# A change to a kernel

A Trainium2 kernel in raw Bass for eight cores. Each change is traced through the code before it is run; then its result is given, and at the end why.

## The inputs

From the reference program:

~~~python
D_MODEL = 4096
BATCH = 1
SEQ = 256
DEPTH = 2
CHUNK = 64
N_META = 16
EPS = 1e-6
NEG_INF = -1e30
A_HEADS = 32
A_KV_HEADS = 4
HEAD_DIM = 64
A_WIDTH = A_HEADS * HEAD_DIM
KV_WIDTH = A_KV_HEADS * HEAD_DIM
WINDOW = 128
WINDOW_CHUNKS = WINDOW // CHUNK
POOL_WINDOWS = (2, 4, 8, 16)
B_GROUPS = len(POOL_WINDOWS)
B_WIDTH = D_MODEL - A_WIDTH
B_GROUP_WIDTH = B_WIDTH // B_GROUPS
C_WIDTH = D_MODEL
CONV_WIDTH = 31
REL_BUCKETS = 32
REL_MAX_DIST = 128
N_EVEN = (DEPTH + 1) // 2
N_ODD = DEPTH // 2
AB_IN = A_WIDTH + 2 * KV_WIDTH + A_WIDTH + B_WIDTH + B_WIDTH
AB_SPLITS = (A_WIDTH, A_WIDTH + KV_WIDTH, A_WIDTH + 2 * KV_WIDTH,
             2 * A_WIDTH + 2 * KV_WIDTH, 2 * A_WIDTH + 2 * KV_WIDTH + B_WIDTH)
C_IN = 3 * C_WIDTH
kernel_name = "hybrid_swa_pool_conformer_trunk"
_drawn_inputs = setup_inputs
def setup_inputs(seed: int = 0) -> dict:
    key = jax.random.key(seed)
    ks = jax.random.split(key, 20)
    f32 = jnp.float32
    nrm = lambda k, shape, s: jax.random.normal(k, shape, f32) * s
    return {
        "x": nrm(ks[0], (BATCH, SEQ, D_MODEL), 1.0),
        "meta_tokens": nrm(ks[1], (N_META, D_MODEL), 1.0),
        "norm_g": 1.0 + nrm(ks[2], (DEPTH, D_MODEL), 0.02),
        "final_norm_g": 1.0 + nrm(ks[3], (D_MODEL,), 0.02),
        "rel_bias": nrm(ks[4], (REL_BUCKETS, A_HEADS), 0.5),
        "w_in_ab": nrm(ks[5], (N_EVEN, D_MODEL, AB_IN), D_MODEL ** -0.5),
        "attn_sinks": nrm(ks[6], (N_EVEN, A_HEADS), 0.5),
        "w_pool": nrm(ks[7], (N_EVEN, B_GROUPS, B_GROUP_WIDTH, B_GROUP_WIDTH), B_GROUP_WIDTH ** -0.5),
        "pool_scale": 1.0 + nrm(ks[8], (N_EVEN, B_WIDTH), 0.05),
        "w_out_ab": nrm(ks[9], (N_EVEN, A_WIDTH + B_WIDTH, D_MODEL), (A_WIDTH + B_WIDTH) ** -0.5),
        "w_in_c": nrm(ks[10], (N_ODD, D_MODEL, C_IN), D_MODEL ** -0.5),
        "dw_w": nrm(ks[11], (N_ODD, CONV_WIDTH, C_WIDTH), CONV_WIDTH ** -0.5),
        "dw_b": nrm(ks[12], (N_ODD, C_WIDTH), 0.02),
        "ln_g": 1.0 + nrm(ks[13], (N_ODD, C_WIDTH), 0.02),
        "ln_b": nrm(ks[14], (N_ODD, C_WIDTH), 0.02),
        "w_out_c": nrm(ks[15], (N_ODD, C_WIDTH, D_MODEL), C_WIDTH ** -0.5),
    }
def setup_inputs(seed=0):
    import zlib
    import numpy as np
    out = dict(_drawn_inputs(seed))
    spreads = {}
    factors = {'norm_g': 3.877,
     'final_norm_g': 8.048,
     'attn_sinks': 64.0,
     'pool_scale': 3.112,
     'dw_b': 4.754,
     'ln_g': 38.569,
     'ln_b': 37.122}
    for name, (base, spread) in spreads.items():
        noise = np.random.default_rng([zlib.crc32(name.encode()), seed]).standard_normal(out[name].shape)
        drawn = base * np.exp(spread * noise) if base else spread * noise
        out[name] = __import__('jax').numpy.asarray(drawn.astype(out[name].dtype))
    for name, factor in factors.items():
        out[name] = (out[name] * factor).astype(out[name].dtype)
    return out
~~~

## The kernel

This version passes the check below. Parts that the changes do not touch are left out, as marked.

~~~python
from contextlib import ExitStack
import math
import numpy as np
import concourse.bass as bass
from concourse import mybir
F32 = mybir.dt.float32
ALU = mybir.AluOpType
ACT = mybir.ActivationFunctionType
AX = mybir.AxisListType
P = 128
D = 4096
KB = D // P
CORES = 8
META, SEQ, CHUNK = 16, 256, 64
OUT = SEQ // CORES
OWN = 2 * OUT
LEAD = 16
HEADS, KV, HD = 32, 4, 64
SCALE = HD ** -0.5
TAPS = 31
POOL_W = (2, 4, 8, 16)
EPS = 1e-6
NEG = -1e30
BUCKETS = 32
SEG = (160, 32, META)
SEG_AT = (0, 160, 192)
KEYS = sum(SEG)
OWN_AT = SEG[0] - OWN
HN0 = OWN_AT - LEAD
HN = LEAD + OWN
OH_AT = (0, SEG[0] + OWN - 1, SEG[0] + SEG[1] + 2 * (OWN - 1))
OHS = KEYS + 3 * (OWN - 1)
PAIRS = HEADS // 2
BIAS_KEYS = 32
BIAS_BANKS = math.ceil(KEYS / BIAS_KEYS)
BGROUP = P // BUCKETS
ROUNDS = 4
RPAIRS = PAIRS // ROUNDS
RING = 12
CH = 2048
STRIP = 512
UNITS = [("q", 2, 16), ("kv", 1, 8), ("u", 2, 16), ("ga", 2, 16), ("pool", 2, 2), ("gb", 2, 16), ("out0", 4, 16),
         ("glu", 8, 16), ("gc", 2, 32), ("out1", 2, 32)]
NCH = {_n: _w for _n, _k, _w in UNITS}
CHUNKS = sum(_k * _w for _n, _k, _w in UNITS)
COLS = {}
NCOL = 0
for _n, _k in (("g0", KB), ("mask", KEYS), ("inv", 4 * OWN), ("sink", PAIRS), ("g1", KB), ("lng", KB), ("lnb", KB),
               ("dwb", KB), ("pscale", KB // 2), ("dww", KB * TAPS)):
    COLS[_n] = NCOL
    NCOL += _k
EARLY = COLS["g1"]
MATS = ("ident", "same_own", "own_to_out", "same_out")
KV_AFTER = (("q", 0, 12), ("q", 1, 0), ("q", 1, 4), ("q", 1, 8), ("q", 1, 12), ("u", 0, 0), ("u", 0, 4), ("u", 0, 7))
def streamed():
    order = []
    for name, k, n in UNITS:
        for i in range(k):
            for j in range(n if name != "kv" else 0):
                order.append((name, i, j))
                if (name, i, j) in KV_AFTER:
                    order.append(("kv", 0, KV_AFTER.index((name, i, j))))
    return order
PLACE = {chunk: c for c, chunk in enumerate(streamed())}
def place(name, k, j):
    return PLACE[name, k, j]
ROW = 4
SINGLE = 4
def transfers():
    out, c = [], 0
    while c < CHUNKS:
        n = 1 if c + ROW > CHUNKS - SINGLE else ROW
        out.append((c, n))
        c += n
    return out
LANDED = {}
_count = [0] * RING
for _c, _n in transfers():
    _count[_c % RING] += 16
    LANDED.update({_c + _i: (_c % RING, _count[_c % RING]) for _i in range(_n)})
def end(name, k):
    return place(name, k, NCH[name] - 1) + 1
def build(nc, wstream, xt, cols_in, oh_in, relb_in, mats_in, gf_in, out):
    with ExitStack() as ctx:
        def sb(name, shape):
            return ctx.enter_context(nc.sbuf_tensor(name, shape, F32))
        def sem(name):
            return ctx.enter_context(nc.semaphore(name))
# ... lines 89 to 94 left out
        h = sb("h", [P, 4, STRIP])
        own_store = sb("own", [P, KB * HN])
        hown = own_store[:, :].rearrange("p (k t) -> p k t", k=KB)
        h1T = own_store[:, 0:KB * OWN].rearrange("p (k t) -> p k t", k=KB)
        pa = sb("pool_sum_a", [P, 8, HN])
        pb = sb("pool_sum_b", [P, 8, HN])
# ... lines 101 to 111 left out
        lg = sb("logits", [P, RPAIRS, KEYS])
        pt = sb("probs_t", [P, 2, STRIP])
        sga = q_store
        small = sb("small", [P, 8, RPAIRS])
# ... lines 116 to 127 left out
        def carve(n, start=None):
            nonlocal at
            at = at if start is None else start
            at += n
            assert at <= 10752
            return work[:, at - n:at]
        xT = carve(KB * KEYS, 0).rearrange("p (k t) -> p k t", k=KB)
        sq = carve(2 * 4 * KEYS).rearrange("p (s k t) -> p s k t", s=2, k=4)
        sq_sum = carve(8 * KEYS).rearrange("p (g t) -> p g t", g=8)
        ya = carve(2 * STRIP, 0).rearrange("p (n c) -> p n c", n=2)
# ... lines 138 to 142 left out
        dT = carve(2 * STRIP).rearrange("p (n b c) -> p n b c", n=2, b=4)
        yb = carve(2 * STRIP).rearrange("p (n c) -> p n c", n=2)
# ... lines 145 to 152 left out
        ps = ctx.enter_context(nc.psum_tensor("ps", [P, 8, STRIP], F32))
        def col(name, i=0, n=1):
            return cols[:, COLS[name] + i:COLS[name] + i + n]
        def mat(name):
            return mats[:, MATS.index(name), :]
        def blocks(name, k0, n, t):
            return col(name, k0, n).unsqueeze(2).broadcast_to([P, n, t])
        raw_full = [sem(f"raw_full{s}") for s in range(RING)]
        chunks_used = sem("chunks_used")
# ... lines 162 to 184 left out
        q_copied = sem("q_copied")
        q_turned = sem("q_turned")
        qT_ready = sem("qT_ready")
        kT_ready = sem("kT_ready")
        v_ready = sem("v_ready")
        s_done = sem("scores_done")
        s_out = sem("scores_out")
# ... lines 192 to 195 left out
        pt_ready = sem("probs_t_ready")
        pv_done = sem("pv_done")
        ya_out = sem("attention_out")
        d_copied = sem("pooled_u_copied")
        d_turned = sem("pooled_u_turned")
        dT_ready = sem("pooled_u_t_ready")
        gate_a = sem("gate_a_ready")
        gate_b = sem("gate_b_ready")
        ya_ready = sem("ya_ready")
        yb_ready = sem("yb_ready")
        y_turned = sem("y_turned")
# ... lines 207 to 236 left out
        def _(sp):
            for g in range(8):
                sp.dma_start(xT[:, 4 * g:4 * g + 4, :], xt[:, 4 * g:4 * g + 4, :]).then_inc(x_loaded[g], 16)
            for c, n in transfers():
                if c + n > RING:
                    sp.wait_ge(chunks_used, c + n - RING)
                sp.dma_start(raw[:, c % RING:c % RING + n, :].rearrange("p n w -> p (n w)"),
                             wstream[:, c:c + n, :].rearrange("p n w -> p (n w)")).then_inc(raw_full[c % RING], 16)
            for m in range(2):
                sp.wait_ge(out_ready[m], 1)
                sp.dma_start(out[:, m, :], gf[:, m, :]).then_inc(out_done, 16)
            sp.wait_ge(out_done, 32)
        @block.gpsimd
        def _(pool):
            nc.gpsimd.memset(relb[:, :, :], 0.0).then_inc(relb_clear, 1)
            nc.gpsimd.memset(ones[:, :], 1.0).then_inc(ones_set, 1)
        @block.tensor
        def _(pe):
            def landed(c):
                slot, count = LANDED[c]
                pe.wait_ge(raw_full[slot], count)
            def unit(name, k, bank, stationary, free=None, hooks=(), ready=(), onto=None):
                hooks, ready = dict(hooks), dict(ready)
                n = NCH[name]
                strips = 4 if n == KB else 2
                rows = P // strips
                per = CH // (STRIP * strips)
                k_blocks = n * per
                for j in range(n):
                    for task in hooks.get(j, ()):
                        task()
                    if j == 0 and free:
                        pe.wait_ge(*free)
                    if j == 0 and onto is not None:
                        nc.tensor.matmul(ps[:, bank, :], mat("ident"), onto, start=True, stop=False)
                    if j in ready:
                        pe.wait_ge(*ready[j])
                    c = place(name, k, j)
                    landed(c)
                    for kk in range(per):
                        kb = per * j + kk
                        for s in range(strips):
                            w = raw[:, c % RING, STRIP * (strips * kk + s):STRIP * (strips * kk + s + 1)]
                            mm = nc.tensor.matmul(ps[rows * s:rows * s + rows, bank, :], stationary(kb, s), w,
                                                  start=kb == 0 and onto is None, stop=kb == k_blocks - 1)
                    mm.then_inc(chunks_used, 1)
            def input_squares():
                pe.wait_ge(ones_set, 1)
                for g in range(8):
                    pe.wait_ge(sq_added, g + 1)
                    mm = nc.tensor.matmul(ps[:, 4, 0:KEYS], ones[:, :], sq_sum[:, g, :], start=g == 0, stop=g == 7)
                mm.then_inc(sq_summed, 1)
                pe.wait_ge(mats_in_s, 16)
                for kb in range(KB):
                    rows, at_ = slice(64 * (kb // 4 % 2), 64 * (kb // 4 % 2) + 64), P * (kb % 4)
                    mm = nc.tensor.matmul(ps[rows, kb // 8, at_:at_ + P], xT[:, kb, OWN_AT:OWN_AT + OWN],
                                          mat("ident"), start=True, stop=True)
                mm.then_inc(h_turned0, 1)
            def bias_product(t):
                def task():
                    pe.wait_ge(tables_in, 16 * (1 + BGROUP))
                    if t >= 3:
                        pe.wait_ge(bias_out, t - 2)
                    for k in range(BIAS_KEYS * t, min(BIAS_KEYS * t + BIAS_KEYS, KEYS), BGROUP):
                        s = max(i for i in range(3) if k >= SEG_AT[i])
                        o = OH_AT[s] + SEG[s] - 1 - (k - SEG_AT[s])
                        at_ = PAIRS * (k - BIAS_KEYS * t)
                        for half in range(2):
                            mm = nc.tensor.matmul(ps[64 * half:64 * half + 64, 5 + t % 3, at_:at_ + BGROUP * PAIRS],
                                                  oh[:, o:o + OWN], relb[:, half, :], start=True, stop=True)
                    mm.then_inc(bias_mm, 1)
                return task
            def turn(bank, src, done, *waits):
                def task():
                    for s, n in waits:
                        pe.wait_ge(s, n)
                    for b in range(4):
                        tr = nc.tensor.transpose(ps[:, bank, P * b:P * b + P], src[:, P * b:P * b + P], mat("ident"))
                    tr.then_inc(done, 1)
                return task
            def scores(r, *waits):
                def task():
                    pe.wait_ge(qT_ready, r // 2 + 1)
                    for s, n in waits:
                        pe.wait_ge(s, n)
                    for par in range(2):
                        rows = slice(64 * par, 64 * par + 64)
                        for b in range(2):
                            for half in range(2):
                                mm = nc.tensor.matmul(
                                    ps[64 * half:64 * half + 64, 4 + par, KEYS * b:KEYS * b + KEYS],
                                    qT[rows, r // 2, 2 * (r % 2) + b, OWN * half:OWN * half + OWN],
                                    kT[rows, 2 * (r // 2) + half, :], start=True, stop=True)
                    mm.then_inc(s_done, 1)
                return task
            def probs_turn(r, *waits):
                def task():
                    pe.wait_ge(exp_done, r + 1)
                    for s, n in waits:
                        pe.wait_ge(s, n)
                    for e in range(RPAIRS):
                        nc.tensor.transpose(ps[:, 6, P * e:P * e + P], lg[:, e, 0:P], mat("ident"))
                        tr = nc.tensor.transpose(ps[0:KEYS - P, 7, P * e:P * e + P], lg[:, e, P:KEYS], mat("ident"))
                    tr.then_inc(p_turned, 1)
                return task
            def weighted_values(r):
                def task():
                    pe.wait_ge(pt_ready, r + 1)
                    pe.wait_ge(s_out, r + 1)
                    for e in range(RPAIRS):
                        par, b = e // 2, e % 2
                        for half in range(2):
                            o = ps[64 * half:64 * half + 64, 4, HD * (2 * b + par):HD * (2 * b + par) + HD]
                            lhs = slice(P * e + OWN * half, P * e + OWN * half + OWN)
                            kv = slice(HD * (2 * (r // 2) + half), HD * (2 * (r // 2) + half) + HD)
                            nc.tensor.matmul(o, pt[:, 0, lhs], v[:, 0, kv], start=True, stop=False)
                            mm = nc.tensor.matmul(o, pt[0:KEYS - P, 1, lhs], v[0:KEYS - P, 1, kv],
                                                  start=False, stop=True)
                    mm.then_inc(pv_done, 1)
                return task
            def keys_values(j):
                def task():
                    if j == 0:
                        pe.wait_ge(win_ready, KB)
                        pe.wait_ge(bias_out, BIAS_BANKS)
                    c = place("kv", 0, j)
                    landed(c)
                    for kk in range(4):
                        kb = 4 * j + kk
                        w = raw[:, c % RING, STRIP * kk:STRIP * kk + STRIP]
                        first, last = kb == 0, kb == KB - 1
                        for b in range(2):
                            nc.tensor.matmul(ps[:, 4 + b, 0:KEYS], w[:, P * b:P * b + P], xT[:, kb, :],
                                             start=first, stop=last)
                        nc.tensor.matmul(ps[:, 6, 0:KV * HD], xT[:, kb, 0:P], w[:, KV * HD:], start=first, stop=last)
                        mm = nc.tensor.matmul(ps[0:KEYS - P, 7, 0:KV * HD], xT[:, kb, P:KEYS], w[:, KV * HD:],
                                              start=first, stop=last)
                    mm.then_inc(chunks_used, 1)
                return task
            def hidden_sums():
                pe.wait_ge(h_squared, 4)
                nc.tensor.matmul(ps[:, 4, 0:4], mat("same_own"), ssq[:, :], start=True, stop=True)
                nc.tensor.matmul(ps[:, 4, 4:8], mat("own_to_out"), ssq[:, :], start=True, stop=True)\
                    .then_inc(rms1_mm, 1)
            def channel_sums(src, bank, ready, n, done):
                def task():
                    pe.wait_ge(ready, n)
                    for kb in range(KB):
                        mm = nc.tensor.matmul(ps[:, bank, 0:OUT], ones[:, :], src[:, kb, :],
                                              start=kb == 0, stop=kb == KB - 1)
                    mm.then_inc(done, 1)
                return task
            def spread_gain():
                pe.wait_ge(gf_in_s, 16)
                pe.wait_ge(centred, 1)
                pe.wait_ge(var_ready, 3)
                for m in range(2):
                    mm = nc.tensor.matmul(ps[:, 4 + m, :], gf_rows[:, 0:P],
                                          gf_rows[:, P + STRIP * m:P + STRIP * m + STRIP], start=True, stop=True)
                mm.then_inc(gf_mm, 1)
            input_squares()
            def own(kb, s):
                return hown[:, kb, LEAD:HN]
            def kv_hooks(name, k):
                return {j + 1: [keys_values(i)] for i, (n, m, j) in enumerate(KV_AFTER) if (n, m) == (name, k)}
            unit("q", 0, 0, own, free=(h_in, 1), ready={j: (hn_ready, 2 * j + 2) for j in range(16)},
                 hooks=kv_hooks("q", 0) | {1 + 3 * t // 2: [bias_product(t)] for t in range(BIAS_BANKS)})
            unit("q", 1, 1, own, free=(h_in, 2), hooks=kv_hooks("q", 1) | {
                2: [turn(2, q[:, 0, :], q_turned, (q_copied, 1), (h_in, 3))]})
            unit("u", 0, 2, lambda kb, s: hp0[:, s, kb, :], free=(qT_ready, 1), ready={0: (pooled, 8)},
                 hooks=kv_hooks("u", 0) | {
                10: [turn(6, q[:, 1, :], q_turned, (q_copied, 2), (v_ready, 1)), scores(0, (kT_ready, 1))],
                15: [probs_turn(0, (qT_ready, 2))]})
            unit("u", 1, 3, lambda kb, s: hp1[:, s, kb, :], free=(h_in, 4), ready={0: (pooled, 16)}, hooks={
                1: [weighted_values(0)], 3: [scores(1, (ya_out, 1))], 8: [probs_turn(1, (pt_ready, 1))],
                11: [weighted_values(1)], 13: [turn(5, d[:, 0, :], d_turned, (d_copied, 1), (s_out, 2))]})
            unit("ga", 0, 0, own, hooks={
                2: [scores(2, (ya_out, 2), (dT_ready, 1))], 7: [probs_turn(2, (pt_ready, 2))],
                10: [weighted_values(2)], 12: [turn(5, d[:, 1, :], d_turned, (d_copied, 2), (s_out, 3))]})
            unit("ga", 1, 1, own, hooks={
                2: [scores(3, (ya_out, 3), (dT_ready, 2))], 7: [probs_turn(3, (pt_ready, 3))],
                10: [weighted_values(3)]})
            for n in range(2):
                unit("pool", n, 2 + n, lambda kb, s: dT[:, n, kb, OWN * s:OWN * s + OWN], free=(d_copied, n + 1))
            unit("gb", 0, 0, own, free=(gate_a, 1), hooks={
                4: [turn(6, ya[:, 0, :], y_turned, (ya_ready, 1), (pt_ready, 4))],
                8: [turn(7, ya[:, 1, :], y_turned, (ya_ready, 2))]})
            unit("gb", 1, 1, own, free=(gate_a, 2), hooks={
                6: [turn(4, yb[:, 0, :], y_turned, (yb_ready, 1), (ya_out, 4))]})
            for n in range(4):
                unit("out0", n, (2 + n) % 4, lambda kb, s: yT[:, kb, :],
                     free=((yb_ready, 1), (yb_ready, 2), (gate_b, 1), (gate_b, 2))[n],
                     ready={0: (yT_ready, 3), 12: (yT_ready, 4)} if n == 0 else (),
                     hooks={4: [turn(5, yb[:, 1, :], y_turned, (yb_ready, 2))] if n == 0 else
                            [turn(6 + (n - 1) % 2, h[:, n - 1, :], h_turned, (h_ready, n),
                                  (yT_ready if n < 3 else h1T_ready, (1, 2, 1)[n - 1]))]})
            def h1(kb, s):
                return h1T[:, kb, :]
            for n in range(4):
                hooks_v = {4: [turn(5, u[:, (n - 1) % 2, :], u_turned, (u_ready, n),
                                    (uT_ready, n - 1) if n > 1 else (yT_ready, 4))]} if n else \
                    {2: [hidden_sums], 4: [turn(7, h[:, 3, :], h_turned, (h_ready, 4), (h1T_ready, 2))]}
                unit("glu", 2 * n, (2 + 2 * n) % 4, h1, free=(h_ready, 1 + 2 * n) if n < 2 else (u_ready, n - 1),
                     hooks=hooks_v, ready={0: (h1T_ready, 3), 12: (h1T_ready, 4)} if n == 0 else ())
                unit("glu", 2 * n + 1, (3 + 2 * n) % 4, h1,
                     free=(h_ready, 2 + 2 * n) if n < 2 else (sig_done, n - 1))
            def h1_out(kb, s):
                return h1T[:, kb, OWN - OUT:OWN]
            unit("gc", 0, 2, h1_out, free=(u_ready, 3), hooks={
                3: [turn(5, u[:, 1, :], u_turned, (u_ready, 4), (uT_ready, 3))],
                16: [channel_sums(y, 4, conv_done, 4, ln_mean_mm)],
                24: [channel_sums(sqc, 5, ln_squared, 1, ln_var_mm)]})
            unit("gc", 1, 3, h1_out, free=(sig_done, 3), hooks={
                6: [turn(6, sgc[:, 0, :], c_turned, (gate_c, 1))], 12: [spread_gain]})
            def yc(kb, s):
                return ycT[:, kb, :]
            pe.wait_ge(h1q_ready, 1)
            unit("out1", 0, 0, yc, free=(u_ready, 4), onto=h1q[:, 0, :], ready={0: (yc_ready, 1), 16: (yc_ready, 2)}, hooks={
                4: [turn(7, sgc[:, 1, :], c_turned, (gate_c, 2))]})
            unit("out1", 1, 1, yc, free=(sig_done, 4), onto=h1q[:, 1, :])
            pe.wait_ge(h2_squared, 2)
            pe.wait_ge(gf_ready, 1)
# ... lines 459 to 461 left out
        def _(dve):
            steps = 0
            def after(ins):
                nonlocal steps
                steps += 1
                ins.then_inc(dve_step, 1)
                return steps
            def variance(src, r):
                nc.vector.tensor_scalar(r[:, 0, :], src, 1.0 / D, EPS, ALU.mult, ALU.add).then_inc(var_ready, 1)
            def inverse_root(k, r):
                var, t, root = r[:, 0, :], r[:, 1, :], r[:, 2, :]
                dve.wait_ge(root_ready, k)
                n = after(nc.vector.reciprocal(root, root))
                dve.wait_ge(dve_step, n)
                n = after(nc.vector.tensor_tensor(t, root, root, ALU.mult))
                dve.wait_ge(dve_step, n)
                n = after(nc.vector.scalar_tensor_tensor(t, t, -0.5, var, ALU.mult, ALU.mult))
                dve.wait_ge(dve_step, n)
                return nc.vector.scalar_tensor_tensor(root, t, 1.5, root, ALU.add, ALU.mult)
            def bias_masked(t):
                k0, k1 = BIAS_KEYS * t, min(BIAS_KEYS * t + BIAS_KEYS, KEYS)
                n = k1 - k0
                dve.wait_ge(bias_mm, t + 1)
                nc.vector.tensor_tensor(
                    bias[:, :, k0:k1], ps[:, 5 + t % 3, 0:PAIRS * n].rearrange("p (k j) -> p j k", j=PAIRS),
                    col("mask", k0, n).unsqueeze(1).broadcast_to([P, PAIRS, n]), ALU.add).then_inc(bias_out, 1)
            def pool_tokens(n):
                for k0 in range(0, KB, 8):
                    src = hown[:, k0:k0 + 8, :]
                    a, w = src, 1
                    for f in range(2):
                        while w < POOL_W[2 * n + f]:
                            b = pb if a is pa else pa
                            i = after(nc.vector.tensor_tensor(b[:, :, 2 * w - 1:], a[:, :, 2 * w - 1:],
                                                              a[:, :, w - 1:HN - w], ALU.add))
                            dve.wait_ge(dve_step, i)
                            a, w = b, 2 * w
                        inv = col("inv", OWN * (2 * n + f), OWN).unsqueeze(1).broadcast_to([P, 8, OWN])
                        dst = hp[n][:, f, k0:k0 + 8, :]
                        i = after(nc.vector.tensor_tensor(dst, a[:, :, LEAD:], inv, ALU.mult))
                        dve.wait_ge(dve_step, i)
                        nc.vector.tensor_tensor(dst, dst, src[:, :, LEAD:], ALU.subtract).then_inc(pooled, 1)
            def softmax_max(r):
                n, b0 = r // 2, 2 * (r % 2)
                tab = bias[:, 8 * n:8 * n + 8, :].rearrange("p (a b) k -> p a b k", a=2)[:, :, b0:b0 + 2, :]
                sink = col("sink", 8 * n, 8).rearrange("p (a b) -> p a b", a=2)[:, :, b0:b0 + 2]
                def two(x):
                    return x.rearrange("p (a b) -> p a b", a=2)
                dve.wait_ge(s_done, r + 1)
                nc.vector.scalar_tensor_tensor(
                    lg[:, :, :].rearrange("p (a b) k -> p a (b k)", a=2), ps[:, 4:6, 0:2 * KEYS], SCALE,
                    tab.rearrange("p a b k -> p a (b k)"), ALU.mult, ALU.add).then_inc(s_out, 1)
                dve.wait_ge(s_out, r + 1)
                i = after(nc.vector.tensor_reduce(mx, lg[:, :, :], AX.X, ALU.max))
                dve.wait_ge(dve_step, i)
                i = after(nc.vector.tensor_tensor(two(mx), two(mx), sink, ALU.max))
                dve.wait_ge(dve_step, i)
                nc.vector.tensor_scalar(nm, mx, -1.0, None, ALU.mult).then_inc(nm_ready, 1)
                dve.wait_ge(nm_ready, r + 1)
                nc.vector.tensor_tensor(two(sd), two(nm), sink, ALU.add).then_inc(sd_ready, 1)
            def softmax_sum(r):
                dve.wait_ge(exp_done, r + 1)
                i = after(nc.vector.tensor_tensor(tot, sm, es, ALU.add))
                dve.wait_ge(dve_step, i)
                return after(nc.vector.reciprocal(rec, tot))
            def attention_out(r, i):
                dve.wait_ge(pv_done, r + 1)
                dve.wait_ge(dve_step, i)
                o = 256 * (r % 2)
                nc.vector.tensor_tensor(
                    ya[:, r // 2, o:o + 256].rearrange("p (b a c) -> p b a c", b=2, a=2),
                    ps[:, 4, 0:256].rearrange("p (b a c) -> p b a c", b=2, a=2),
                    rec.rearrange("p (a b) -> p b a", a=2).unsqueeze(3).broadcast_to([P, 2, 2, HD]),
                    ALU.mult).then_inc(ya_out, 1)
            def turned(bank):
                return ps[:, bank, :].rearrange("p (b f t) -> p f b t", b=4, f=2)
            def by_strip(x, k0):
                return x[:, k0:k0 + 8, :].rearrange("p (f b) t -> p f b t", f=2)
            def scaled(name, k0):
                return by_strip(blocks(name, k0, 8, OWN), 0)
            for g in range(8):
                dve.wait_ge(sq_ready, g + 1)
                nc.vector.tensor_reduce(sq_sum[:, g, :], sq[:, g % 2, :, :].rearrange("p k t -> p t k"), AX.X, ALU.add)\
                    .then_inc(sq_added, 1)
            dve.wait_ge(sq_summed, 1)
            variance(ps[:, 4, 0:KEYS], root0)
            i = after(inverse_root(1, root0))
            dve.wait_ge(dve_step, i)
            dve.wait_ge(cols_in_s, 16)
            rstd0 = root0[:, 2, :]
            for kb in range(KB):
                nc.vector.scalar_tensor_tensor(hown[:, kb, :], xT[:, kb, HN0:HN0 + HN], col("g0", kb),
                                               rstd0[:, HN0:HN0 + HN], ALU.mult, ALU.mult).then_inc(hn_ready, 1)
            dve.wait_ge(h_turned0, 1)
            for kb in range(KB):
                dve.wait_ge(hn_ready, kb + 1)
                nc.vector.scalar_tensor_tensor(xT[:, kb, :], xT[:, kb, :], col("g0", kb), rstd0, ALU.mult, ALU.mult)\
                    .then_inc(win_ready, 1)
            for t in range(BIAS_BANKS):
                bias_masked(t)
            pool_tokens(0)
            dve.wait_ge(chunks_used, end("kv", 0))
            for kv in range(KV):
                src = ps[64 * (kv % 2):64 * (kv % 2) + 64, 4 + kv // 2, 0:KEYS]
                for half in range(2):
                    ins = nc.vector.tensor_copy(kT[64 * half:64 * half + 64, kv, :], src)
            ins.then_inc(kT_ready, 1)
            dve.wait_ge(bias_out, BIAS_BANKS)
            for r in range(ROUNDS):
                softmax_max(r)
                i = softmax_sum(r)
                if r == 0:
                    pool_tokens(1)
                attention_out(r, i)
            for n in range(2):
                dve.wait_ge(gate_a, n + 1)
                dve.wait_ge(ya_out, 4)
                nc.vector.tensor_tensor(ya[:, n, :], ya[:, n, :], sga[:, n, :], ALU.mult).then_inc(ya_ready, 1)
            for n in range(2):
                dve.wait_ge(y_turned, n + 1)
                nc.vector.tensor_copy(by_strip(yT, 8 * n), turned(6 + n)).then_inc(yT_ready, 1)
            for n in range(2):
                dve.wait_ge(gate_b, n + 1)
                nc.vector.tensor_tensor(yb[:, n, :], ps[:, 2 + n, :], sga[:, n, :], ALU.mult).then_inc(yb_ready, 1)
                dve.wait_ge(y_turned, n + 3)
                dve.wait_ge(late_in, 16)
                nc.vector.tensor_tensor(by_strip(yT, 16 + 8 * n), turned(4 + n), scaled("pscale", 8 * n), ALU.mult)\
                    .then_inc(yT_ready, 1)
            def hidden(n):
                dve.wait_ge(chunks_used, end("out0", n))
                nc.vector.tensor_tensor(h[:, n, :], ps[:, (2 + n) % 4, :], h[:, n, :], ALU.add).then_inc(h_ready, 1)
            def hidden_t(n):
                dve.wait_ge(h_turned, n + 1)
                nc.vector.tensor_tensor(by_strip(h1T, 8 * n), turned(6 + n % 2), scaled("g1", 8 * n), ALU.mult)\
                    .then_inc(h1T_ready, 1)
            for n in range(4):
                hidden(n)
                if n < 3:
                    hidden_t(n)
            dve.wait_ge(rms1_mm, 1)
            i = after(nc.vector.tensor_reduce(ssum[:, :], ps[:, 4, 0:8].rearrange("p (v n) -> p v n", v=2), AX.X,
                                              ALU.add))
# ... lines 604 to 608 left out
            for s in range(4):
                ins = nc.vector.tensor_copy(h1q[OUT * s:OUT * s + OUT, :, :],
                                            h[64 * (s % 2) + OUT:64 * (s % 2) + OWN, s // 2::2, :])
            ins.then_inc(h1q_ready, 1)
            def glu(n):
                dve.wait_ge(sig_done, n + 1)
                dve.wait_ge(rstd1_ready, 1)
                nc.vector.scalar_tensor_tensor(u[:, n % 2, :], ps[:, (2 + 2 * n) % 4, :], root1[:, 2, 0:1], sg[:, n % 2, :],
                                               ALU.mult, ALU.mult).then_inc(u_ready, 1)
            def convolve(n):
                dve.wait_ge(uT_ready, n + 1)
                for f in range(2):
                    k0 = 8 * n + 4 * f
                    first = uT[:, n % 2, 4 * f:4 * f + 4, OWN - OUT - TAPS + 1:OWN]
                    windows = bass.AP(first.tensor, first.offset, [first.ap[0], first.ap[1], (1, OUT), (1, TAPS)])
                    taps = col("dww", TAPS * k0, 4 * TAPS).rearrange("p (k s) -> p k s", k=4).unsqueeze(2)
                    i = after(nc.vector.tensor_tensor(prod, windows, taps.broadcast_to([P, 4, OUT, TAPS]), ALU.mult))
                    dve.wait_ge(dve_step, i)
                    i = after(nc.vector.tensor_reduce(y[:, k0:k0 + 4, :], prod, AX.X, ALU.add))
                    dve.wait_ge(dve_step, i)
                yn = y[:, 8 * n:8 * n + 8, :]
                nc.vector.tensor_tensor(yn, yn, blocks("dwb", 8 * n, 8, OUT), ALU.add).then_inc(conv_done, 1)
            for n in range(4):
                glu(n)
                convolve(n)
            def tokens(row):
                return row.unsqueeze(1).broadcast_to([P, KB, OUT])
            dve.wait_ge(ln_mean_mm, 1)
            i = after(nc.vector.tensor_scalar(mu[:, :], ps[:, 4, 0:OUT], 1.0 / D, None, ALU.mult))
# ... lines 638 to 644 left out
            dve.wait_ge(dve_step, i)
            i = after(nc.vector.tensor_tensor(y, y, blocks("lng", 0, KB, OUT), ALU.mult))
            dve.wait_ge(dve_step, i)
            nc.vector.tensor_tensor(y, y, blocks("lnb", 0, KB, OUT), ALU.add).then_inc(ln_scaled, 1)
            dve.wait_ge(ln_silu, 1)
            for m in range(2):
# ... lines 651 to 666 left out
        def _(act):
            def copy(dst, src, done):
                nc.scalar.activation(dst, src, ACT.Copy).then_inc(done, 1)
            def root(k, r):
                act.wait_ge(var_ready, k)
                nc.scalar.activation(r[:, 2, :], r[:, 0, :], ACT.Sqrt).then_inc(root_ready, 1)
# ... lines 673 to 677 left out
            act.dma_start(mats[:, :, :], mats_in).then_inc(mats_in_s, 16)
            act.dma_start(cols[:, 0:EARLY], cols_in[:, 0:EARLY]).then_inc(cols_in_s, 16)
            for g in range(8):
                act.wait_ge(x_loaded[g], 16)
                if g >= 2:
                    act.wait_ge(sq_added, g - 1)
                nc.scalar.activation(sq[:, g % 2, :, :], xT[:, 4 * g:4 * g + 4, :], ACT.Square).then_inc(sq_ready, 1)
            root(1, root0)
            act.dma_start(cols[:, EARLY:], cols_in[:, EARLY:]).then_inc(late_in, 16)
            act.wait_ge(h_turned0, 1)
            for n in range(4):
                copy(h[:, n, :], ps[:, n, :], h_in)
            def q_copy(n):
                act.wait_ge(chunks_used, end("q", n))
                copy(q[:, n, :], ps[:, n, :], q_copied)
            def q_t(n):
                act.wait_ge(q_turned, n + 1)
                copy(qT[:, n, :, :].rearrange("p b c -> p (b c)"), ps[:, (2, 6)[n], :], qT_ready)
            q_copy(0)
            q_t(0)
            q_copy(1)
            act.wait_ge(chunks_used, end("kv", 0))
            nc.scalar.activation(v[0:KEYS - P, 1, :], ps[0:KEYS - P, 7, 0:KV * HD], ACT.Copy)
            copy(v[:, 0, :], ps[:, 6, 0:KV * HD], v_ready)
            q_t(1)
            def exps(r):
                act.wait_ge(nm_ready, r + 1)
                for e in range(RPAIRS):
                    nc.scalar.activation(lg[:, e, :], lg[:, e, :], ACT.Exp, bias=nm[:, e:e + 1],
                                         accum_out=sm[:, e:e + 1])
                act.wait_ge(sd_ready, r + 1)
                nc.scalar.activation(es, sd, ACT.Exp).then_inc(exp_done, 1)
            def probs_t(r):
                act.wait_ge(p_turned, r + 1)
                nc.scalar.activation(pt[0:KEYS - P, 1, :], ps[0:KEYS - P, 7, :], ACT.Copy)
                copy(pt[:, 0, :], ps[:, 6, :], pt_ready)
            def d_copy(n):
                act.wait_ge(chunks_used, end("u", n))
                copy(d[:, n, :], ps[:, 2 + n, :], d_copied)
            def d_t(n):
                act.wait_ge(d_turned, n + 1)
                copy(dT[:, n, :, :].rearrange("p b c -> p (b c)"), ps[:, 5, :], dT_ready)
            def gate_silu(name, n, bank, done):
                act.wait_ge(chunks_used, end(name, n))
                nc.scalar.activation(sga[:, n, :], ps[:, bank, :], ACT.Silu).then_inc(done, 1)
            exps(0)
            probs_t(0)
            for n in range(2):
                d_copy(n)
                exps(n + 1)
                probs_t(n + 1)
                d_t(n)
            gate_silu("ga", 0, 0, gate_a)
            exps(3)
            probs_t(3)
            gate_silu("ga", 1, 1, gate_a)
            act.wait_ge(s_out, ROUNDS)
            act.dma_start(gf_rows, gf_in).then_inc(gf_in_s, 16)
            for n in range(2):
                act.wait_ge(ya_ready, 2)
                gate_silu("gb", n, n, gate_b)
            for n in range(4):
                act.wait_ge(h_ready, n + 1)
                if n:
                    act.wait_ge(h_squared, n)
                nc.scalar.activation(sqh, h[:, n, :], ACT.Square, accum_out=ssq[:, n:n + 1]).then_inc(h_squared, 1)
            root(2, root1)
            act.wait_ge(rstd1_ready, 1)
            for n in range(4):
                act.wait_ge(chunks_used, end("glu", 2 * n + 1))
                if n >= 2:
                    act.wait_ge(u_ready, n - 1)
                nc.scalar.activation(sg[:, n % 2, :], ps[:, (3 + 2 * n) % 4, :], ACT.Sigmoid, scale=root1[:, 2, 0:1])\
                    .then_inc(sig_done, 1)
                act.wait_ge(u_turned, n + 1)
                if n >= 2:
                    act.wait_ge(conv_done, n - 1)
                copy(uT[:, n % 2, :, :].rearrange("p (f b) t -> p f b t", f=2),
                     ps[:, 5, :].rearrange("p (b f t) -> p f b t", b=4, f=2), uT_ready)
            act.wait_ge(centred, 1)
# ... lines 758 to 761 left out
            for m in range(2):
                act.wait_ge(chunks_used, end("gc", m))
                nc.scalar.activation(sgc[:, m, :], ps[:, 2 + m, :], ACT.Silu, scale=root1[:, 2, 1:2]).then_inc(gate_c, 1)
            act.wait_ge(gf_mm, 1)
            copy(gf[:, :, :], ps[:, 4:6, :], gf_ready)
            for m in range(2):
                act.wait_ge(chunks_used, end("out1", m))
                if m:
                    nc.scalar.activation(warm[:, :], ones[:, 0:1], ACT.Sqrt)
# ... lines 771 to 776 left out
def buckets(rel):
    n = np.abs(rel)
    nf = np.maximum(n, 1).astype(np.float32)
    large = 8 + (np.log(nf / np.float32(8)) / np.float32(math.log(16.0)) * np.float32(8)).astype(np.int32)
    return np.where(rel > 0, 16, 0) + np.where(n < 8, n, np.minimum(large, 15))
def core_tables(core):
    q0 = META + OUT * core - OUT
    seg0 = (q0 + OWN - SEG[0], q0 + OWN if core % 2 == 0 else q0 + OWN - SEG[0] - SEG[1], 0)
    keys = np.concatenate([np.arange(a, a + n) for a, n in zip(seg0, SEG)])
    queries = q0 + np.arange(OWN)
    chunk_q, chunk_k = (queries - META) // CHUNK, (keys - META) // CHUNK
    band = (keys[None] >= META) & (queries[:, None] >= META) & (chunk_k[None] <= chunk_q[:, None]) \
        & (chunk_k[None] >= chunk_q[:, None] - 1)
    seen = np.where(np.arange(KEYS)[None] >= SEG_AT[2], True, band)
    mask = np.where(seen, 0.0, NEG).astype(np.float32)
    rel = np.concatenate([a + n - 1 - np.arange(n + OWN - 1) - q0 for a, n in zip(seg0, SEG)])
    wide = np.concatenate([np.full(BGROUP, -1), buckets(rel)])
    onehot = np.concatenate([wide[None, BGROUP - j:BGROUP - j + OHS] == np.arange(BUCKETS)[:, None]
# ... lines 795 to 797 left out
def kernel(**inputs):
    import concourse.bacc as bacc
    from concourse.bass_utils import run_bass_kernel_spmd
    a = {k: np.asarray(v) for k, v in inputs.items()}
    w_ab, w_c = a["w_in_ab"][0], a["w_in_c"][0]
    def two(w, n):
        cut = w.reshape(w.shape[0] // 256, 2, P, n, 1024)
        return cut.transpose(3, 0, 2, 1, 4).reshape(-1, P, CH)
    def four(w):
        return w.reshape(KB, P, 2, CH).transpose(2, 0, 1, 3).reshape(-1, P, CH)
    kv = w_ab[:, 2048:2560].reshape(8, 4, P, STRIP).transpose(0, 2, 1, 3).reshape(8, P, CH)
    wp = a["w_pool"][0]
    glu = np.stack([w_c[:, :D].reshape(D, 4, 1024), w_c[:, D:2 * D].reshape(D, 4, 1024)], 2).reshape(D, 2 * D)
    parts = {"q": two(w_ab[:, 0:2048], 2), "kv": kv, "u": two(w_ab[:, 4608:6656], 2), "ga": two(w_ab[:, 2560:4608], 2),
             "pool": np.concatenate([two(np.concatenate([wp[2 * n], wp[2 * n + 1]], 1), 1) for n in range(2)]),
             "gb": two(w_ab[:, 6656:8704], 2), "out0": two(a["w_out_ab"][0], 4), "glu": two(glu, 8),
             "gc": four(w_c[:, 2 * D:]), "out1": four(a["w_out_c"][0])}
    wstream = np.stack([parts[name][NCH[name] * k + j] for name, k, j in streamed()], 1)
    def chan(v):
        return v.reshape(-1, P).T
# ... lines 818 to 840 left out
    aps = {k: nc.dram_tensor(k, v.shape, F32, kind="ExternalInput").ap() for k, v in in_maps[0].items()}
    out = nc.dram_tensor("out_t", (P, 2, STRIP), F32, kind="ExternalOutput").ap()
# ... lines 843 to 845 left out
    parts = [np.asarray(r.results[c]["out_t"]).reshape(4, OUT, 2, STRIP).transpose(1, 2, 0, 3).reshape(OUT, D)
             for c in range(CORES)]
    return np.concatenate(parts, 0).reshape(1, SEQ, D)
~~~

## The check

Each version is built for the chip and then run in the instruction-level simulator with its race detector on. The run must end, and the outputs must be finite and agree with the reference within bounds. A version can fail by a data race, a semaphore race, a deadlock, NaN or inf, wrong values, a read of memory that it has not written, or a refusal by the build. The simulator fills memory that was never written with NaN and refuses most reads of bytes that still belong to an earlier tile.

## Change 1, to the kernel above

~~~diff
--- before.py
+++ after.py
@@ -39,10 +39,12 @@
 RING = 12
 CH = 2048
 STRIP = 512
-UNITS = [("q", 2, 16), ("kv", 1, 8), ("u", 2, 16), ("ga", 2, 16), ("pool", 2, 2), ("gb", 2, 16), ("out0", 4, 16),
-         ("glu", 8, 16), ("gc", 2, 32), ("out1", 2, 32)]
-NCH = {_n: _w for _n, _k, _w in UNITS}
-CHUNKS = sum(_k * _w for _n, _k, _w in UNITS)
+UNITS = {"q": (2, 16), "kv": (1, 8), "u": (2, 16), "ga": (2, 16), "pool": (2, 2), "gb": (2, 16), "out0": (4, 16),
+         "glu": (8, 16), "gc": (2, 32), "out1": (2, 32)}
+STAGES = ([("q", 0), ("q", 1), ("u", 0), ("ga", 0), ("ga", 1), ("u", 1), ("gb", 0), ("pool", 0), ("pool", 1), ("gb", 1)]
+          + [(name, k) for name in ("out0", "glu", "gc", "out1") for k in range(UNITS[name][0])])
+NCH = {name: n for name, (_, n) in UNITS.items()}
+CHUNKS = sum(k * n for k, n in UNITS.values())
 COLS = {}
 NCOL = 0
 for _n, _k in (("g0", KB), ("mask", KEYS), ("inv", 4 * OWN), ("sink", PAIRS), ("g1", KB), ("lng", KB), ("lnb", KB),
@@ -51,15 +53,14 @@
     NCOL += _k
 EARLY = COLS["g1"]
 MATS = ("ident", "same_own", "own_to_out", "same_out")
-KV_AFTER = (("q", 0, 12), ("q", 1, 0), ("q", 1, 4), ("q", 1, 8), ("q", 1, 12), ("u", 0, 0), ("u", 0, 4), ("u", 0, 7))
+KV_AFTER = (("q", 1, 3), ("q", 1, 9), ("q", 1, 15), ("u", 0, 5), ("u", 0, 11), ("ga", 0, 1), ("ga", 0, 6), ("ga", 0, 10))
 def streamed():
     order = []
-    for name, k, n in UNITS:
-        for i in range(k):
-            for j in range(n if name != "kv" else 0):
-                order.append((name, i, j))
-                if (name, i, j) in KV_AFTER:
-                    order.append(("kv", 0, KV_AFTER.index((name, i, j))))
+    for name, k in STAGES:
+        for j in range(NCH[name]):
+            order.append((name, k, j))
+            if (name, k, j) in KV_AFTER:
+                order.append(("kv", 0, KV_AFTER.index((name, k, j))))
     return order
 PLACE = {chunk: c for c, chunk in enumerate(streamed())}
 def place(name, k, j):
@@ -400,29 +401,29 @@
             def kv_hooks(name, k):
                 return {j + 1: [keys_values(i)] for i, (n, m, j) in enumerate(KV_AFTER) if (n, m) == (name, k)}
             unit("q", 0, 0, own, free=(h_in, 1), ready={j: (hn_ready, 2 * j + 2) for j in range(16)},
-                 hooks=kv_hooks("q", 0) | {1 + 3 * t // 2: [bias_product(t)] for t in range(BIAS_BANKS)})
+                 hooks={2 + 2 * t: [bias_product(t)] for t in range(BIAS_BANKS)})
             unit("q", 1, 1, own, free=(h_in, 2), hooks=kv_hooks("q", 1) | {
                 2: [turn(2, q[:, 0, :], q_turned, (q_copied, 1), (h_in, 3))]})
             unit("u", 0, 2, lambda kb, s: hp0[:, s, kb, :], free=(qT_ready, 1), ready={0: (pooled, 8)},
-                 hooks=kv_hooks("u", 0) | {
-                10: [turn(6, q[:, 1, :], q_turned, (q_copied, 2), (v_ready, 1)), scores(0, (kT_ready, 1))],
-                15: [probs_turn(0, (qT_ready, 2))]})
+                 hooks=kv_hooks("u", 0))
+            unit("ga", 0, 0, own, hooks=kv_hooks("ga", 0) | {
+                13: [turn(6, q[:, 1, :], q_turned, (q_copied, 2), (v_ready, 1)), scores(0, (kT_ready, 1))]})
+            unit("ga", 1, 1, own, hooks={
+                1: [probs_turn(0, (qT_ready, 2))], 4: [weighted_values(0)], 6: [scores(1, (ya_out, 1))],
+                10: [probs_turn(1, (pt_ready, 1))], 13: [weighted_values(1)], 15: [scores(2, (ya_out, 2))]})
             unit("u", 1, 3, lambda kb, s: hp1[:, s, kb, :], free=(h_in, 4), ready={0: (pooled, 16)}, hooks={
-                1: [weighted_values(0)], 3: [scores(1, (ya_out, 1))], 8: [probs_turn(1, (pt_ready, 1))],
-                11: [weighted_values(1)], 13: [turn(5, d[:, 0, :], d_turned, (d_copied, 1), (s_out, 2))]})
-            unit("ga", 0, 0, own, hooks={
-                2: [scores(2, (ya_out, 2), (dT_ready, 1))], 7: [probs_turn(2, (pt_ready, 2))],
-                10: [weighted_values(2)], 12: [turn(5, d[:, 1, :], d_turned, (d_copied, 2), (s_out, 3))]})
-            unit("ga", 1, 1, own, hooks={
-                2: [scores(3, (ya_out, 3), (dT_ready, 2))], 7: [probs_turn(3, (pt_ready, 3))],
-                10: [weighted_values(3)]})
+                3: [probs_turn(2, (pt_ready, 2))], 6: [weighted_values(2)], 8: [scores(3, (ya_out, 3))],
+                10: [turn(5, d[:, 0, :], d_turned, (d_copied, 1), (s_out, 4))],
+                12: [probs_turn(3, (pt_ready, 3))], 15: [weighted_values(3)]})
+            unit("gb", 0, 0, own, free=(gate_a, 1), hooks={
+                1: [turn(5, d[:, 1, :], d_turned, (d_copied, 2), (dT_ready, 1))],
+                5: [turn(6, ya[:, 0, :], y_turned, (ya_ready, 1), (pt_ready, 4))],
+                9: [turn(7, ya[:, 1, :], y_turned, (ya_ready, 2))]})
             for n in range(2):
-                unit("pool", n, 2 + n, lambda kb, s: dT[:, n, kb, OWN * s:OWN * s + OWN], free=(d_copied, n + 1))
-            unit("gb", 0, 0, own, free=(gate_a, 1), hooks={
-                4: [turn(6, ya[:, 0, :], y_turned, (ya_ready, 1), (pt_ready, 4))],
-                8: [turn(7, ya[:, 1, :], y_turned, (ya_ready, 2))]})
+                unit("pool", n, 2 + n, lambda kb, s: dT[:, n, kb, OWN * s:OWN * s + OWN], free=(d_copied, n + 1),
+                     ready={0: (dT_ready, n + 1)})
             unit("gb", 1, 1, own, free=(gate_a, 2), hooks={
-                6: [turn(4, yb[:, 0, :], y_turned, (yb_ready, 1), (ya_out, 4))]})
+                8: [turn(4, yb[:, 0, :], y_turned, (yb_ready, 1), (ya_out, 4))]})
             for n in range(4):
                 unit("out0", n, (2 + n) % 4, lambda kb, s: yT[:, kb, :],
                      free=((yb_ready, 1), (yb_ready, 2), (gate_b, 1), (gate_b, 2))[n],
@@ -485,8 +486,8 @@
                 nc.vector.tensor_tensor(
                     bias[:, :, k0:k1], ps[:, 5 + t % 3, 0:PAIRS * n].rearrange("p (k j) -> p j k", j=PAIRS),
                     col("mask", k0, n).unsqueeze(1).broadcast_to([P, PAIRS, n]), ALU.add).then_inc(bias_out, 1)
-            def pool_tokens(n):
-                for k0 in range(0, KB, 8):
+            def pool_tokens(n, *parts):
+                for k0 in parts:
                     src = hown[:, k0:k0 + 8, :]
                     a, w = src, 1
                     for f in range(2):
@@ -559,7 +560,7 @@
                     .then_inc(win_ready, 1)
             for t in range(BIAS_BANKS):
                 bias_masked(t)
-            pool_tokens(0)
+            pool_tokens(0, 0, 8, 16, 24)
             dve.wait_ge(chunks_used, end("kv", 0))
             for kv in range(KV):
                 src = ps[64 * (kv % 2):64 * (kv % 2) + 64, 4 + kv // 2, 0:KEYS]
@@ -569,10 +570,11 @@
             dve.wait_ge(bias_out, BIAS_BANKS)
             for r in range(ROUNDS):
                 softmax_max(r)
-                i = softmax_sum(r)
-                if r == 0:
-                    pool_tokens(1)
-                attention_out(r, i)
+                if r < 2:
+                    pool_tokens(1, 16 * r)
+                attention_out(r, softmax_sum(r))
+                if r < 2:
+                    pool_tokens(1, 16 * r + 8)
             for n in range(2):
                 dve.wait_ge(gate_a, n + 1)
                 dve.wait_ge(ya_out, 4)
@@ -582,6 +584,7 @@
                 nc.vector.tensor_copy(by_strip(yT, 8 * n), turned(6 + n)).then_inc(yT_ready, 1)
             for n in range(2):
                 dve.wait_ge(gate_b, n + 1)
+                dve.wait_ge(chunks_used, end("pool", n))
                 nc.vector.tensor_tensor(yb[:, n, :], ps[:, 2 + n, :], sga[:, n, :], ALU.mult).then_inc(yb_ready, 1)
                 dve.wait_ge(y_turned, n + 3)
                 dve.wait_ge(late_in, 16)
@@ -693,9 +696,16 @@
             def q_t(n):
                 act.wait_ge(q_turned, n + 1)
                 copy(qT[:, n, :, :].rearrange("p b c -> p (b c)"), ps[:, (2, 6)[n], :], qT_ready)
+            def d_copy(n):
+                act.wait_ge(chunks_used, end("u", n))
+                copy(d[:, n, :], ps[:, 2 + n, :], d_copied)
+            def d_t(n):
+                act.wait_ge(d_turned, n + 1)
+                copy(dT[:, n, :, :].rearrange("p b c -> p (b c)"), ps[:, 5, :], dT_ready)
             q_copy(0)
             q_t(0)
             q_copy(1)
+            d_copy(0)
             act.wait_ge(chunks_used, end("kv", 0))
             nc.scalar.activation(v[0:KEYS - P, 1, :], ps[0:KEYS - P, 7, 0:KV * HD], ACT.Copy)
             copy(v[:, 0, :], ps[:, 6, 0:KV * HD], v_ready)
@@ -711,26 +721,21 @@
                 act.wait_ge(p_turned, r + 1)
                 nc.scalar.activation(pt[0:KEYS - P, 1, :], ps[0:KEYS - P, 7, :], ACT.Copy)
                 copy(pt[:, 0, :], ps[:, 6, :], pt_ready)
-            def d_copy(n):
-                act.wait_ge(chunks_used, end("u", n))
-                copy(d[:, n, :], ps[:, 2 + n, :], d_copied)
-            def d_t(n):
-                act.wait_ge(d_turned, n + 1)
-                copy(dT[:, n, :, :].rearrange("p b c -> p (b c)"), ps[:, 5, :], dT_ready)
             def gate_silu(name, n, bank, done):
                 act.wait_ge(chunks_used, end(name, n))
                 nc.scalar.activation(sga[:, n, :], ps[:, bank, :], ACT.Silu).then_inc(done, 1)
-            exps(0)
-            probs_t(0)
-            for n in range(2):
-                d_copy(n)
-                exps(n + 1)
-                probs_t(n + 1)
-                d_t(n)
             gate_silu("ga", 0, 0, gate_a)
+            for r in range(2):
+                exps(r)
+                probs_t(r)
+            gate_silu("ga", 1, 1, gate_a)
+            exps(2)
+            probs_t(2)
             exps(3)
+            d_t(0)
             probs_t(3)
-            gate_silu("ga", 1, 1, gate_a)
+            d_copy(1)
+            d_t(1)
             act.wait_ge(s_out, ROUNDS)
             act.dma_start(gf_rows, gf_in).then_inc(gf_in_s, 16)
             for n in range(2):
~~~

### Trace

1. The diff, hunk by hunk.
 a. `UNITS` becomes a dict and `STAGES` gives the stream order: q0, q1, u0, ga0, ga1, u1, gb0, pool0, pool1, gb1, then the rest.
 b. `KV_AFTER` has new places, and `streamed()` walks `STAGES`. This touches many chunks' place, ring slot and `chunks_used` count.
 c. PE: bias products move to hooks `2 + 2 * t`; kv hooks are attached to q1, u0 and ga0; score, probability and d transposes move (banks 4 to 7); the pool units gain `ready` on `dT_ready`.
 d. DVE: `pool_tokens` takes parts; the round loop interleaves them; `yb` gains a wait on `end("pool", n)`.
 e. ACT: `d_copy(0)` goes before the kv copies, and the gates and exps are reordered (`sga`, `d`, `dT`, `pt`).

2. Totals. Chunks are 32+8+32+32+4+32+64+128+64+64 = 460. `STAGES` covers every k of every unit but kv, and each of the eight `KV_AFTER` entries names a chunk that exists: (q,1,15), for example, is the last of q1. So `streamed()` emits all 460 and `PLACE` is complete.

3. Places by hand.
 - q0 is 0..15 and q1 j0..3 is 16..19, then kv0 = 20.
 - q1 j4..9 is 21..26, kv1 = 27, q1 j10..15 is 28..33, kv2 = 34.
 - u0 j0..5 is 35..40, kv3 = 41, j6..11 is 42..47, kv4 = 48, j12..15 is 49..52.
 - ga0 j0..1 is 53..54, kv5 = 55, j2..6 is 56..60, kv6 = 61, j7..10 is 62..65, kv7 = 66, j11..15 is 67..71.
 - ga1 is 72..87, u1 88..103, gb0 104..119, pool 120..123, gb1 124..139, out0 140..203, glu 204..331, gc 332..395, out1 396..459.

4. Does PE consume every kv chunk? `kv_hooks` returns `{j + 1: [keys_values(i)] ...}`. For q1 the keys are 4, 10 and 16. `unit` runs `for j in range(n): for task in hooks.get(j, ())` with n = 16, so j ends at 15. Key 16 is never looked up, and nothing follows the loop that would run leftover tasks. u0's keys are 6 and 12, ga0's are 2, 7 and 11, all below 16. So `keys_values(2)` is never issued. No other place calls it: `kv_hooks("u", 0)` selects only entries with (n, m) == ("u", 0).

5. Consequences of the missing task. Its four k blocks, 8..11, are missing from the K and V sums, and its `mm.then_inc(chunks_used, 1)` is missing. All other increments of `chunks_used` come from `unit` and the other seven tasks, one each, so the total is 459.

6. Does the SP ring stall or race? For the row 44..47 the wait is `chunks_used >= 36`; that count now comes after chunk 36 is used, which is later than needed, hence safe. Chunk 34 lies in the row 32..35, one DMA on `raw_full[8]`, and PE waits for that row through chunks 32, 33 and 35. Its landing therefore precedes the next refill of those slots. The last single transfer, chunk 459, waits for 448, which is reached. SP's stream finishes.

7. Which `end(...)` wait stalls first, with the count one short after chunk 34?
 - `end("q", 1)` = 34 is met by chunk 33, before the gap.
 - `end("u", 0)` = 53 is met after ga0 j0.
 - `end("kv", 0)` = 67 is met after ga0 j11 (chunk 67), and the dependent hook sits at 13.
 - `end("ga", 0)` = 72 is met by ga1 j0; hook 1 of ga1 needs `exp_done` 1, which follows that gate on ACT. It passes by exactly one chunk.
 - `end("ga", 1)` = 88 is met by u1 j0; hook 3 needs round 2.
 - `end("u", 1)` = 104 is met by gb0 j0; hook 1 needs `d_copied` 2.
 - `end("gb", 1)` = 140 is met by out0 j0, whose `ready` asks only `yT_ready` 3.
 - `end("out0", 3)` = 204 is met by glu j0, whose `ready` asks `h1T_ready` 3; that comes from the turn in out0 3.
 - `end("glu", 7)` = 332 is met by gc0 j0, freed by `u_ready` 3; the turn for `u_ready` 4 is at hook 3.
 - `end("gc", 1)` = 396 is met by out1 j0, and its turn is at hook 4.
 None of these stalls.

8. The last one: ACT runs `act.wait_ge(chunks_used, end("out1", m))`; for m = 1 it is 460. PE's last chunk brings the count to 459. PE then waits `pe.wait_ge(h2_squared, 2)`, and no PE increment of `chunks_used` is left in its program. ACT's work for m = 1 lies behind the wait for 460. The squares' lines are left out, but the wait on 460 is printed and cannot be met on any schedule.

9. Is there a race earlier? Bank 0: ga0 overwrites q0's result; PE passed `(q_copied, 1)` at q1 hook 2. Bank 1: ga1 follows ga0 hook 13, which waited `(q_copied, 2)`. Banks 6 and 7: `v_ready` 1 comes after both v copies. The copy of bank 7 carries no increment, but the Trainium skill's PSUM page states ScalarE queues are strict FIFO. Bank 5: d0's turn waits `s_out` 4, d1's waits `dT_ready` 1, and yb1's follows pool1's `dT_ready` 2.

10. `sga = q_store`: the ga0 gate writes it after `q_t(1)`, which waited `q_turned` 2, so the transposes have read q. The gb gates wait `ya_ready` 2. These are ordered.

11. Cycle among rounds and pooling? u1 needs `pooled` 16; the last part follows `attention_out(1)`, which needs `weighted_values(1)` at ga1 hook 13, before u1. `scores(2)` at hook 15 needs `ya_out` 2, given by the same op. No cycle. The new `end("pool", 1)` = 124 is met by gb1 j0.

12. `d_copy(0)` now writes `d` while kv tasks still read `xT`. The declaration of `d` is in left-out lines, so whether it shares bytes with `xT` cannot be settled here and nothing is charged to it.

13. Weighing. The dropped task makes values wrong too, since a kv block is missing, but a comparison needs a run that ends. The wait for 460 with 459 increments holds on every schedule, so the forecast is a hang at the tail. The unseen placement of `d` is the only earlier fault that this trace leaves open, and it is unsupported by a printed line.

Verdict before the run: it deadlocks (chance of passing: 2 in 100).

### Result

The version deadlocked.

~~~text
DeadlockException: Deadlock detected!
simulate(): machine quiescent with 16 timeline(s) still parked — deadlock:
  Core 0: ACT is stuck at I-3861 (Activation, kernel.py:775): chunks_used (Sem112) is 459 and must be >= 460. Everything found on this core that adds to it has run; PE I-3232 (Matmult, kernel.py:281) is the last in program order.
  Core 0: PL is stuck at
~~~

## Trying a fix

Step 4 found it: key 16 for `("q", 1, 15)` is never looked up, so `keys_values(2)` is lost. ACT's I-3861, with `chunks_used` 459 against 460, is step 8's wait; PE I-3232 is the last increment. The message is cut after "PL is stuck at".

~~~diff
--- before.py
+++ after.py
@@ -54,5 +54,5 @@
 EARLY = COLS["g1"]
 MATS = ("ident", "same_own", "own_to_out", "same_out")
-KV_AFTER = (("q", 1, 3), ("q", 1, 9), ("q", 1, 15), ("u", 0, 5), ("u", 0, 11), ("ga", 0, 1), ("ga", 0, 6), ("ga", 0, 10))
+KV_AFTER = (("q", 1, 3), ("q", 1, 9), ("q", 1, 14), ("u", 0, 5), ("u", 0, 11), ("ga", 0, 1), ("ga", 0, 6), ("ga", 0, 10))
 def streamed():
     order = []
~~~

The third kv task gets key 15, which `unit` reaches. Stream and PE then agree: kv2 is chunk 33 and q1's last is 34, with `end("q", 1)` at 35. All 460 increments arrive, and blocks 8..11 enter K and V. Every later `end` wait now opens one chunk earlier, exactly at its unit's last product. The remaining risk is the unseen placement of `d` under the early `d_copy(0)`, or another overlap that the hang hid. Chance of passing: 88 in 100.

The patched version passed the check.

The run confirms that the count reaches 460 and that the outputs agree with the reference within bounds; the patched version was not run on a chip. The patch cures the fault: `keys_values(2)` is issued, and `streamed()` keeps the same order as PE. It gives up only the third kv place, one q1 chunk earlier than the change had put it. No other printed hook key reaches its unit's trip count.

## Why change 1 failed

The rule comes from the code: `unit` runs a hook only if its key is below `n`, while `streamed()` places and counts a kv chunk after any j, the last included. Before the change every j in `KV_AFTER` was at most 12, so every key was at most 13.

A chip would be harmed too (not run): the debugging page of the Trainium skill lists an unsatisfiable semaphore wait as a cause of a hang.

The trace in hindsight. The forecast before the change's run was right. Step 4 decided it, by setting the q1 keys 4, 10 and 16 against j ending at 15; steps 5 and 8 gave the count and the place of the stall. Step 12 left open whether `d` shares bytes with `xT`. `d_copy(0)` is in the same place in the patched version, which passed with the race detector on, so the doubt is settled for the simulator. The missing k blocks 8 to 11 are a further effect of the dropped task; no run compared the values that it would have left.

To carry over. When a table of positions feeds a lookup by `j + 1` inside a loop over j, check that every resulting key is below the trip count, since a task filed past the end is dropped silently while its chunk is still streamed and counted in `end(...)`.
